# A change to a kernel

A Trainium2 kernel in raw Bass. Each change is traced through the code before it is run; then its result is given, and at the end why.

## The inputs

From the reference program:

~~~python
D_MODEL = 2048
BATCH = 1
SEQ = 256
DEPTH = 1
MEM_LEN = 256
HEAD_DIM = 128
D_MIX = D_MODEL
N_MOBA_HEADS = D_MIX // 2 // HEAD_DIM
MOBA_WIDTH = N_MOBA_HEADS * HEAD_DIM
N_MEM_HEADS = 4
MEM_WIDTH = N_MEM_HEADS * HEAD_DIM
POOL_WIDTH = D_MIX - MOBA_WIDTH - MEM_WIDTH
POOL_WINDOWS = (2, 4, 8, 16)
N_POOL_GROUPS = len(POOL_WINDOWS)
POOL_GROUP_DIM = POOL_WIDTH // N_POOL_GROUPS
MOBA_BLOCK = 256
MOBA_TOPK = 3
QUERY_CHUNK = 32
EPS = 1e-6
IN_SIZES = (MOBA_WIDTH, MOBA_WIDTH, MOBA_WIDTH, MOBA_WIDTH,
            POOL_WIDTH, POOL_WIDTH,
            MEM_WIDTH, MEM_WIDTH)
D_IN = sum(IN_SIZES)
IN_OFFSETS = [int(o) for o in np.cumsum(IN_SIZES)[:-1]]
kernel_name = "hybrid_moba_pool_memory_layer"
_drawn_inputs = setup_inputs
def setup_inputs(seed: int = 0) -> dict:
    key = jax.random.key(seed)
    ks = jax.random.split(key, 11)
    f32 = jnp.float32
    x = jax.random.normal(ks[0], (BATCH, SEQ, D_MODEL), f32)
    mem = jax.random.normal(ks[1], (BATCH, MEM_LEN, D_MODEL), f32)
    norm_g = 1.0 + 0.02 * jax.random.normal(ks[2], (DEPTH, D_MODEL), f32)
    mem_norm_g = 1.0 + 0.02 * jax.random.normal(ks[3], (DEPTH, D_MODEL), f32)
    w_in = jax.random.normal(ks[4], (DEPTH, D_MODEL, D_IN), f32) * D_MODEL ** -0.5
    w_mem_kv = jax.random.normal(ks[5], (DEPTH, D_MODEL, 2 * MEM_WIDTH), f32) * D_MODEL ** -0.5
    w_pool = jax.random.normal(ks[6], (DEPTH, N_POOL_GROUPS, POOL_GROUP_DIM, POOL_GROUP_DIM), f32) * POOL_GROUP_DIM ** -0.5
    pool_scale = 1.0 + 0.1 * jax.random.normal(ks[7], (DEPTH, POOL_WIDTH), f32)
    w_out = jax.random.normal(ks[8], (DEPTH, D_MIX, D_MODEL), f32) * D_MIX ** -0.5
    final_norm_g = 1.0 + 0.02 * jax.random.normal(ks[9], (D_MODEL,), f32)
    return {"x": x, "mem": mem, "norm_g": norm_g, "mem_norm_g": mem_norm_g,
            "w_in": w_in, "w_mem_kv": w_mem_kv, "w_pool": w_pool,
            "pool_scale": pool_scale, "w_out": w_out, "final_norm_g": final_norm_g}
def setup_inputs(seed=0):
    import zlib
    import numpy as np
    out = dict(_drawn_inputs(seed))
    spreads = {}
    factors = {'norm_g': 7.001, 'mem_norm_g': 8.0, 'final_norm_g': 2.789}
    for name, (base, spread) in spreads.items():
        noise = np.random.default_rng([zlib.crc32(name.encode()), seed]).standard_normal(out[name].shape)
        drawn = base * np.exp(spread * noise) if base else spread * noise
        out[name] = __import__('jax').numpy.asarray(drawn.astype(out[name].dtype))
    for name, factor in factors.items():
        out[name] = (out[name] * factor).astype(out[name].dtype)
    return out
~~~

## The kernel

This version passes the check below. Parts that the changes do not touch are left out, as marked.

~~~python
from contextlib import ExitStack
import concourse.bass as bass
from concourse import mybir
F32 = mybir.dt.float32
F32R = mybir.dt.float32r
ALU = mybir.AluOpType
ACT = mybir.ActivationFunctionType
AX = mybir.AxisListType
P = 128
D = 2048
S = 256
M = 256
HD = 128
KT = D // P
COLS = 512
NF = COLS // P
TH = S // P
EPS = 1e-6
SCALE = HD ** -0.5
# ... lines 20 to 30 left out
(MK, MV, Q0, Q1, K0, K1, V0, V1, U, GA0, GA1, GP, QM, GM, OUT0) = range(15)
GROUPS = OUT0 + D // COLS
LAST = GROUPS - 1
OUT1, OUT2 = OUT0 + 1, OUT0 + 2
(M2, M3, M6, N5, M4, M1, N7) = range(GROUPS, GROUPS + 7)
BLOCKS = 2
def pair_units(one, two):
    return ((N5, 0), (M2, 0), (N5, 1), (M2, 1), (one, 4), (M3, 0), (one, 5), (M1, 0), (M3, 1), (one, 6), (M1, 1),
            (M6, 0), (one, 7), (M4, 0), (M4, 1), (M6, 1), (two, 4), (N7, 0), (two, 5), (two, 6), (N7, 1), (two, 7))
# ... lines 40 to 42 left out
PAIRS = ((K0, K1), (V0, V1), (OUT1, OUT2))
KP, VP, OP = range(len(PAIRS))
# ... lines 45 to 65 left out
BANK = {K0: 0, K1: 2, V0: 4, V1: 6, OUT0: 0, OUT1: 4, OUT2: 6, LAST: 0}
TOKENS_ON_ROWS = (MV, K0, K1, V0, V1)
CAUSAL_JOBS = {U: 0, GA0: 1}
MEM_JOB = GM
JOBS = (U, GA0, GM)
FACTOR = {Q0: SCALE, Q1: SCALE, QM: SCALE, GA0: 0.5, GA1: 0.5, GP: 0.5, GM: 0.5}
BRANCHES = (U, GA0, GP, GM)
# ... lines 73 to 75 left out
IN_COLUMN = {Q0: 0, Q1: 1, K0: 2, K1: 3, V0: 4, V1: 5, GA0: 6, GA1: 7, U: 8, GP: 9, QM: 10, GM: 11}
# ... lines 77 to 81 left out
GATES = (GA0, GA1, GP, GM)
LAST_PARTS = (slice(0, COLS // 2), slice(COLS // 2, COLS))
STORED = (slice(0, COLS), slice(COLS, D - COLS))
def build(nc, x, mem, x_t, mem_head, columns, w_in, w_mem_kv, w_pool, w_out, final_g, out):
    with ExitStack() as ctx:
        def sb(name, shape, dt=F32, stack=ctx):
            return stack.enter_context(nc.sbuf_tensor(name, shape, dt))
        def sem(name):
            return ctx.enter_context(nc.semaphore(name))
        sb("up_to_512", [P, 96])
        w_raw = sb("w_raw", [P, RAW, TPP, COLS])
        w_hi = sb("w_hi", [P, SPLIT, TPP, COLS], F32R)
        w_lo = sb("w_lo", [P, SPLIT, TPP, COLS], F32R)
        early = ExitStack()
        xT = sb("xT", [P, KT, 2, S], F32R, early)
        early.close()
        early = ExitStack()
        f567 = sb("f567", [P, BLOCKS, 3, TPP, COLS], F32, early)
        early.close()
        w_end = sb("w_end", [P, SPLIT, 2, TPP, COLS], F32R)
        early = ExitStack()
        mem_raw = sb("mem_raw", [P, KT + KT * S], F32, early)
        x_t_raw = sb("x_t_raw", [P, KT, S], F32, early)
        early.close()
# ... lines 106 to 114 stand in the diff
        x_f567 = sb("x_f567", [P, BLOCKS, 3, TPP, COLS], F32, early)
        early.close()
        yT = sb("yT", [P, KT, 2, S], F32R)
        sb("past_yT", [P, 8 * KT])
        early = ExitStack()
        memT = sb("memT", [P, KT, 2, S], F32R, early)
        early.close()
        early = ExitStack()
        qT = sb("qT", [P, 2 * NF, S], F32, early)
        stage = ExitStack()
        v_f4 = sb("v_f4", [P, BLOCKS, TPP, COLS], F32, stage)
# ... lines 126 to 128 left out
        early = ExitStack()
        mk_hi = sb("mk_hi", [P, NF, S], F32R, early)
        mv_hi = sb("mv_hi", [P, TH, COLS], F32R, early)
# ... lines 132 to 134 left out
        early = ExitStack()
        qmT = sb("qmT", [P, NF, S], F32, early)
        early.close()
        early = ExitStack()
# ... lines 139 to 141 left out
        early = ExitStack()
        s_hi = sb("s_hi", [P, BLOCKS, 4, TPP, P], F32R, early)
        early.close()
        v = sb("v", [P, TH, 2 * COLS])
        s_raw = sb("s_raw", [P, BLOCKS, 4, TPP, P])
        early = ExitStack()
        mkT = sb("mkT", [P, NF, S], F32, early)
        mv = sb("mv", [P, TH, COLS], F32, early)
        early.close()
        early = ExitStack()
        mk_lo = sb("mk_lo", [P, NF, S], F32R, early)
        mv_lo = sb("mv_lo", [P, TH, COLS], F32R, early)
        early.close()
        fg = sb("fg", [P, D])
        early = ExitStack()
        rows = sb("rows", [P, TH, D], F32, early)
# ... lines 158 to 164 stand in the diff
        sum_b = sb("sum_b", [P, NF, PAD + S], F32, early)
        early.close()
        early = ExitStack()
        pooled_hi = sb("pooled_hi", [P, NF, S], F32R, early)
        pooled_lo = sb("pooled_lo", [P, NF, S], F32R, early)
        wp_hi = sb("wp_hi", [P, NF, P], F32R, early)
        wp_lo = sb("wp_lo", [P, NF, P], F32R, early)
        early.close()
        early = ExitStack()
# ... lines 174 to 176 left out
        early = ExitStack()
        f4 = sb("f4", [P, BLOCKS, TPP, COLS], F32, early)
        early.close()
        early = ExitStack()
        end_scaled = sb("end_scaled", [P, TH, COLS], F32, early)
        early.close()
        probs_end = sb("probs_end", [P, NF, 2 * S])
        early = ExitStack()
        s_lo = sb("s_lo", [P, BLOCKS, 4, TPP, P], F32R, early)
        early.close()
        mem_probsT_hi = sb("mem_probsT_hi", [P, NF, 2 * S], F32R)
        early = ExitStack()
        snap = sb("snap", [P, len(SNAPS), COLS], F32, early)
        early.close()
        early = ExitStack()
        k_tok = sb("k_tok", [P, TH, 2 * COLS], F32, early)
        early.close()
        att = sb("att", [P, 2, NF, S])
        early = ExitStack()
        squares = sb("squares", [P, COLS], F32, early)
# ... lines 197 to 213 left out
        ssq = sb("ssq", [P, TH, D // COLS + 1])
# ... lines 215 to 219 left out
        ps = ctx.enter_context(nc.psum_tensor("ps", [P, 8, 512], F32))
# ... lines 221 to 231 left out
        lo_done = sem("lo_done")
# ... lines 233 to 253 left out
        evacuated = sem("evacuated")
# ... lines 255 to 259 left out
        probsT_ready = sem("probsT_ready")
# ... lines 261 to 264 left out
        qm_hi_done = sem("qm_hi_done")
        qm_split = sem("qm_split")
        mem_probsT_split = sem("mem_probsT_split")
        pv_done = sem("pv_done")
        att_ready = sem("att_ready")
        u_ready = sem("u_ready")
        pads_zero = sem("pads_zero")
# ... lines 272 to 277 stand in the diff
        y_ready = sem("y_ready")
        y_hi = sem("y_hi")
        y_lo = sem("y_lo")
        summed = sem("summed")
        sq_done = sem("sq_done")
        weighted = sem("weighted")
        half_used = sem("half_used")
# ... lines 285 to 303 left out
        end = slice(D - COLS, D)
# ... lines 305 to 308 left out
        def mem_columns(i):
            return slice(KT + MEM_CHUNKS[i] * S, KT + (*MEM_CHUNKS, KT)[i + 1] * S)
        def mem_t(kt):
            return mem_raw[:, KT + kt * S:KT + (kt + 1) * S]
        def bank0(g):
            return BANK.get(g, 4 * (g % 2))
        def in_pair(n):
            return K_PAIR <= n < V_END or PAIR <= n < LAST_UNIT
        def pair_of(n):
            return KP if n < V_PAIR else VP if n < PAIR else OP
# ... lines 319 to 324 left out
        def unit_in(q, g, a):
            return LAST_UNIT + a if g == LAST else BEGIN[q] + PAIR_UNITS[q].index((g, a))
        def piece_of(n):
            if in_pair(n):
                q = pair_of(n)
                return FIRST_PIECE[q] + PAIR_LOADS[q].index(unit(n)) if unit(n) in PAIR_LOADS[q] else None
            if n < PAIR:
                return n if n < K_PAIR else n - EXTRA - FEWER
            return OUT_PIECE + LOADS.index(unit(n))
        def slot(p):
            return w_raw[:, p % RAW]
        def whole_of(n):
# ... lines 337 to 340 left out
            return sums4[:, i] if g == N5 else sums567[:, i, {M4: 0, M1: F6, N7: F7}[g]]
        def sums_done(q, f, i):
            return list(SUM_STEPS.values()).index((q, f, i)) + 1
        def snaps_done(q, s):
            return len(SNAPS) * q + SNAPS_ORDER.index(s) + 1
# ... lines 346 to 356 left out
        def _(sp):
# ... lines 358 to 371 left out
            for a in range(HALVED, PPG):
                if TPP * a in MEM_CHUNKS:
                    mem_slices(MEM_CHUNKS.index(TPP * a))
                sp.dma_start(w_raw[:, a], kv_dram[0, a]).then_inc(landed[a], 16)
            sp.dma_start(cols[:, :], columns).then_inc(cols_landed, 16)
            for a in range(PPG):
                sp.wait_ge(lo_done, a + 1)
# ... lines 379 to 382 left out
            def slot_free(q, g, a):
                sp.wait_ge(lo_done, unit_in(q, g, a) + 1)
# ... lines 385 to 394 left out
            def first_of_sums(q, f, dst, dram, column):
                for i in range(BLOCKS):
                    sp.dma_start(dst[:, i], dram[column, 2 * i]).then_inc((f4_landed, f5_landed)[f][q][i], 16)
            for a in range(PPG):
                sp.wait_ge(lo_done, MV * PPG + a + 1)
                load(Q0 * PPG + a, in_dram, IN_COLUMN[Q0], a)
            for a in range(PPG):
# ... lines 402 to 406 left out
                sp.wait_ge(lo_done, Q0 * PPG + a + 1)
                load(Q1 * PPG + a, in_dram, IN_COLUMN[Q1], a)
            for r, (g, a) in enumerate(PAIR_LOADS[KP]):
                if r < RAW:
                    sp.wait_ge(lo_done, Q1 * PPG + r + 1)
# ... lines 412 to 416 left out
            for r, (g, a) in enumerate(PAIR_LOADS[VP]):
# ... lines 418 to 421 left out
                if r == 4:
                    sp.wait_ge(lo_done, unit_in(KP, M4, BLOCKS - 1) + 1)
# ... lines 424 to 428 left out
            with sp.Fori(IN_COLUMN[GA0], IN_COLUMN[GA1] + 1) as g:
                for a in range(PPG):
                    sp.wait_ge(lo_done, g * PPG + ((U - IN_COLUMN[GA0]) * PPG + EXTRA + a + 1))
                    sp.dma_start(w_raw[:, (a - FEWER) % RAW], in_dram[bass.ds(g, 1), a].rearrange("g p t c -> p (g t) c")
                                 ).then_inc(landed[(a - FEWER) % RAW], 16)
            with sp.Fori(IN_COLUMN[GP], IN_COLUMN[GM] + 1) as g:
                for a in range(PPG):
                    sp.wait_ge(lo_done, g * PPG + ((GA1 - IN_COLUMN[GP]) * PPG + EXTRA + a + 1))
                    sp.dma_start(w_raw[:, (a - FEWER) % RAW], in_dram[bass.ds(g, 1), a].rearrange("g p t c -> p (g t) c")
                                 ).then_inc(landed[(a - FEWER) % RAW], 16)
            for a in range(PPG):
                sp.wait_ge(lo_done, GM * PPG + EXTRA + a + 1)
                load(OUT0 * PPG - FEWER + a, out_w_dram, 0, a)
            for r, (g, a) in enumerate(LOADS):
                if r == 1:
                    sp.wait_ge(probs_turned, 2 * len(JOBS))
# ... lines 445 to 448 left out
                if r < RAW:
                    sp.wait_ge(lo_done, OUT0 * PPG + EXTRA + r + 1)
# ... lines 451 to 459 left out
        def _(pool):
# ... lines 461 to 477 left out
            def add_f4(q, dst, dram, column):
                for k in range(BLOCKS):
                    pool.wait_ge(f4_landed[q][k], 16)
                    pool.dma_start(dst[:, k], dram[column, 2 * k], accum_op=ALU.add).then_inc(f4_summed[q][k], 16)
            def add_f5(q, dst, dram, column):
                for k in range(BLOCKS):
                    pool.wait_ge(f5_landed[q][k], 16)
                    pool.dma_start(dst[:, k, 0], dram[column, 2 * k + 1], accum_op=ALU.add).then_inc(f5_summed[q][k], 16)
# ... lines 486 to 491 left out
            pool.wait_ge(evacuated, MK + 1)
# ... lines 493 to 495 left out
            def block_sums(i):
# ... lines 497 to 500 left out
                pool.tensor_tensor(s1, a21, a22, ALU.subtract).then_inc(s_step, 1)
                pool.tensor_tensor(s3, a11, a21, ALU.subtract).then_inc(s_step, 1)
                pool.wait_ge(s_step, 3 * i + 1)
                pool.tensor_tensor(s2, s1, a11, ALU.subtract).then_inc(s_step, 1)
                pool.wait_ge(s_step, 3 * i + 3)
                pool.tensor_tensor(s4, a12, s2, ALU.add).then_inc(s_summed, 1)
            pool.wait_ge(pv_done, 4)
# ... lines 508 to 519 left out
            pool.wait_ge(lo_done, UNITS)
# ... lines 521 to 530 left out
        def _(pe):
            def high_parts_first(n):
                hi, lo = halves_of(n)
                for t in range(TPP):
# ... lines 535 to 545 left out
                    else:
                        pe.wait_ge(lo_done, n + 1)
# ... lines 548 to 551 left out
            def rows_are_features(n, moving):
                hi, lo = halves_of(n)
                g, a = unit(n)
                for t in range(TPP):
                    kt = a * TPP + t
                    for pair in ((0, 1), (2, 3)):
# ... lines 558 to 560 left out
                        for f in pair:
                            m = pe.matmul(ps[:, bank0(g) + f, 0:S], lo[:, t, f * P:(f + 1) * P], moving[:, kt, 0],
                                          start=False, stop=(kt == KT - 1), skip_group_check=True)
                m.then_inc(piece_used, 1)
            def rows_are_tokens(n, stationary, halves=range(TH), last=KT - 1):
                hi, lo = halves_of(n)
                g, a = unit(n)
                for t in range(TPP):
                    kt = a * TPP + t
                    for h in halves:
                        acc = ps[:, bank0(g) + h, :]
                        tok = slice(h * P, (h + 1) * P)
# ... lines 573 to 576 left out
            def block_product(n):
                hi, lo = halves_of(n)
                g, i = unit(n)
                first, second = slice(0, P), slice(P, S)
# ... lines 581 to 584 left out
                bank = {M2: bank0(two) + 1, M1: bank0(two) + 1, M4: bank0(two) + 1, N7: bank0(two) + 1,
                        N5: bank0(one), M6: bank0(one), M3: bank0(two)}[g]
                for t in range(TPP):
                    kt = NF * i + t
                    left = {M2: (rows[:, kt, 0, first], rows[:, kt, 1, first]),
                            M3: (rows[:, kt + TPP, 0, first], rows[:, kt + TPP, 1, first]),
                            N7: (rows[:, kt + TPP, 0, second], rows[:, kt + TPP, 1, second]),
# ... lines 592 to 598 left out
            def pair_piece(n):
# ... lines 600 to 602 left out
                for t in range(TPP):
                    kt = a * TPP + t
                    for h in range(TH):
                        acc = ps[:, bank0(g) + h, :]
                        tok = slice(h * P, (h + 1) * P)
# ... lines 608 to 613 left out
            def last_slices(n, h):
                hi, lo = halves_of(n)
                tok = slice(h * P, (h + 1) * P)
                for i, part in enumerate(LAST_PARTS):
                    acc = ps[:, bank0(LAST) + TH + i, part]
# ... lines 619 to 625 left out
            def scores(g, pair):
                for f in range(2 * pair, 2 * pair + 2):
                    b = bank0(g + 1) + f
                    if g == MEM_JOB:
                        pe.wait_ge(mk_split, 1)
                        pe.wait_ge(qm_split, 1)
                        for h in range(TH):
                            acc = ps[:, b, h * M:(h + 1) * M]
                            tok = slice(h * P, (h + 1) * P)
# ... lines 635 to 637 left out
                    else:
                        pe.wait_ge(kT_ready, 2)
                        head = NF * CAUSAL_JOBS[g] + f
# ... lines 641 to 643 left out
            def turn_probs(g, pair):
                pe.wait_ge(probs_ready, 2 * JOBS.index(g) + pair + 1)
                for f in range(2 * pair, 2 * pair + 2):
                    b = bank0(g + 1) + f
                    if g == MEM_JOB:
# ... lines 649 to 651 left out
                                                 probs_end[:, f, h * M + k * P:h * M + (k + 1) * P], ident[:, :])
                    else:
                        for c in range(3):
                            m = pe.transpose(ps[:, b, c * P:(c + 1) * P], probs[:, f, c * P:(c + 1) * P], ident[:, :])
                m.then_inc(probs_turned, 1)
            def weigh_values(g, pair):
                pe.wait_ge(probsT_ready, 2 * JOBS.index(g) + pair + 1)
# ... lines 659 to 664 stand in the diff
                        acc = ps[:, b, 0:S]
                        own = slice(f * HD, (f + 1) * HD)
                        for k in range(TH):
                            keys = slice(k * S, (k + 1) * S)
                            pe.matmul(acc, mv_hi[:, k, own], mem_probsT_hi[:, f, keys], start=(k == 0), stop=False)
                            pe.matmul(acc, mv_hi[:, k, own], mem_probsT_lo[:, f, keys], start=False, stop=False)
# ... lines 671 to 679 stand in the diff
                for f in range(2 * NF):
                    for h in range(TH):
                        c = (f % 2) * S + h * P
                        m = pe.transpose(ps[:, bank0(K0) + f // 2, c:c + P], k_tok[:, h, f * HD:(f + 1) * HD], ident[:, :])
                m.then_inc(k_turned, 1)
            def keep_warm(count, bank):
                for i in range(count):
                    pe.matmul(ps[:, bank, 0:P], ones[:, :], ones[:, :], start=True, stop=True)
            def unit_of_pair(n):
# ... lines 689 to 700 left out
                pe.wait_ge(lo_done, n + 1)
# ... lines 702 to 704 left out
            for n in range(PAIR):
                g, a = unit(n)
                if n == K_PAIR:
                    pe.wait_ge(evacuated, Q0 + 1)
                if n == V_PAIR:
                    pe.wait_ge(evacuated, Q1 + 1)
# ... lines 711 to 715 left out
                if a == 0 and g >= 2:
                    pe.wait_ge(evacuated, g - 1)
                if a == 0 and g == U:
                    pe.wait_ge(kT_ready, 2)
                if a == 0 and g - 1 in BRANCHES:
                    pe.wait_ge(att_ready, 2 * (BRANCHES.index(g - 1) + 1))
# ... lines 722 to 730 left out
                pe.wait_ge(lo_done, n + 1)
# ... lines 732 to 737 left out
                if g in JOBS:
                    if a == int(g == MEM_JOB):
                        pe.wait_ge(evacuated, g)
                        scores(g, 0)
                        scores(g, 1)
                    if a == 4 + int(g == GA0):
# ... lines 744 to 748 left out
                if g == GP and a == 5:
                    pe.wait_ge(pool_split, 2)
                    for i in range(NF):
                        acc = ps[:, bank0(g + 1) + i, 0:S]
# ... lines 753 to 756 left out
            pe.wait_ge(evacuated, OUT0)
# ... lines 758 to 760 left out
            for n in range(LAST_UNIT, UNITS):
                pe.wait_ge(lo_done, n + 1)
# ... lines 763 to 769 left out
        def _(act):
            def split_hi(n):
                if SPLIT <= n < LAST_UNIT:
                    act.wait_ge(piece_used, n - SPLIT + 1)
                elif n == LAST_UNIT:
                    act.wait_ge(lo_done, LAST_UNIT)
# ... lines 776 to 787 left out
                act.activation(halves_of(n)[0], whole_of(n), ACT.Copy).then_inc(hi_done, 1)
            def split_first_hi(n, t):
                if t == 0:
                    act.wait_ge(first_landed[n], 16)
                    act.activation(w_hi[:, n, 0], w_raw[:, n, 0], ACT.Copy).then_inc(first_hi, 1)
                else:
                    act.wait_ge(landed[n], 16)
                    act.activation(w_hi[:, n, 1], w_raw[:, n, 1], ACT.Copy).then_inc(hi_done, 1)
# ... lines 796 to 800 left out
            def mem_to_hi(kts):
                for kt in kts:
                    if kt == 0:
                        act.wait_ge(mem_first_landed, 16)
                    elif kt in MEM_CHUNKS:
                        act.wait_ge(mem_landed[MEM_CHUNKS.index(kt)], 16)
                    act.activation(memT[:, kt, 0], mem_t(kt), ACT.Copy,
                                   scale=mem_raw[:, kt:kt + 1]).then_inc(mem_hi, 1)
            def x_to_hi(b):
                act.wait_ge(x_landed[b], 16)
                for kt in (2 * b, 2 * b + 1):
                    m = act.activation(xT[:, kt, 0], x_t_raw[:, kt], ACT.Copy,
                                       scale=cols[:, X_GAIN + kt:X_GAIN + kt + 1])
                m.then_inc(x_hi, 1)
            def exps(g, pair):
                j = 2 * JOBS.index(g) + pair
# ... lines 817 to 819 left out
                for f in range(2 * pair, 2 * pair + 2):
                    for h in range(TH):
                        c, w = (h * M, M) if g == MEM_JOB else (h * P, P + h * P)
                        dst = probs_end if g == MEM_JOB else probs
                        m = act.activation(dst[:, f, c:c + w], ps[:, bank0(g + 1) + f, c:c + w], ACT.Exp,
                                           scale=rstd_in[:, 0, h:h + 1],
                                           bias=nmax[:, f, h:h + 1], accum_out=sums[:, f, h:h + 1])
                m.then_inc(exp_done, 1)
# ... lines 828 to 837 stand in the diff
                if g == MEM_JOB:
                    act.wait_ge(y_ready, 2)
                b = bank0(g + 1) + 2 * pair
                act.activation(att[:, min(j, 1), 2 * pair:2 * pair + 2], ps[:, b:b + 2, 0:S],
                               ACT.Copy).then_inc(att_ready, 1)
            def square_sum(h, c, i):
# ... lines 844 to 848 left out
            def squares_of(g):
                c = (g - OUT0) * COLS
                act.wait_ge(summed, g - OUT0 + 1)
                for h in range(TH):
                    square_sum(h, slice(c, c + COLS), g - OUT0)
# ... lines 854 to 874 left out
            for n in range(PAIR):
                g, a = unit(n)
                if in_pair(n):
                    if unit(n) in SNAPS:
                        one, two = PAIRS[pair_of(n)]
                        bank = bank0(one) if g == N5 else bank0(two) + 1
                        h = int(g in (N5, M4))
                        dst = k_tok if one == K0 else v
                        dst = {M2: dst[:, 0, COLS:], N5: dst[:, 1, 0:COLS], M1: dst[:, 0, 0:COLS],
# ... lines 884 to 886 left out
                        act.activation(dst, ps[:, bank, :], ACT.Copy,
# ... lines 888 to 891 left out
                    if n == MEM_ROWS:
                        act.wait_ge(lo_done, unit_in(VP, M4, 0) + 1)
                        act.wait_ge(f67_done, sums_done(VP, F7, 0))
                        for h in range(TH):
                            act.dma_start(mem_rows[:, h], mem_dram[h]).then_inc(rows_landed[TH + h], 16)
                    if n == K_COPIED:
                        act.wait_ge(k_turned, 1)
                        act.wait_ge(f67_done, sums_done(VP, F6, BLOCKS - 1))
                        for j in range(2):
                            act.activation(kT[:, NF * j:NF * (j + 1), :].rearrange("p (b f) s -> p b (f s)", b=2),
                                           ps[:, bank0(K0) + 2 * j:bank0(K0) + 2 * j + 2, :], ACT.Copy).then_inc(kT_ready, 1)
                    continue
                if a == PPG - 1 and g < OUT0 and g not in TOKENS_ON_ROWS:
                    act.wait_ge(piece_used, n + 1)
                    if g >= 1:
                        act.wait_ge(evacuated, g)
                    if g - 1 in GATES:
                        act.wait_ge(y_ready, GATES.index(g - 1) + 1)
                    act.activation(part_b[:, :, :], ps[:, bank0(g):bank0(g) + NF, S:2 * S], ACT.Copy,
# ... lines 911 to 915 left out
                if g == MEM_JOB and a == 0:
                    act.wait_ge(evacuated, QM + 1)
                    act.activation(qm_hi[:, :, :], qmT[:, :, :], ACT.Copy).then_inc(qm_hi_done, 1)
# ... lines 919 to 929 left out
                spread(n)
                if g == GP and a == 1:
                    act.wait_ge(mk_scaled, 1)
                    act.activation(mk_hi[:, :, :], mkT[:, :, :], ACT.Copy).then_inc(mk_hi_done, 1)
                if g == GP and a == 2:
                    act.wait_ge(wp_landed, 16)
# ... lines 936 to 941 stand in the diff
                if g in JOBS:
                    if a == int(g == MEM_JOB):
                        exps(g, 0)
                        exps(g, 1)
                    if a == 4 + int(g == GA0):
                        copy_probsT(g, 0)
# ... lines 948 to 951 left out
                if g == OUT0 and a == 0:
                    act.wait_ge(pv_done, 6)
                    for h in range(TH):
                        act.dma_start(x_res[:, h], x_dram[h]).then_inc(res_landed, 16)
                if g == GP and a == 5:
                    act.wait_ge(mixed, 1)
                    act.wait_ge(y_ready, 1)
                    for i in range(NF):
                        m = act.activation(att[:, 0, i], ps[:, bank0(g + 1) + i, 0:S], ACT.Copy,
# ... lines 961 to 963 left out
                if g in GATES and a == PPG - 1:
                    act.wait_ge(evacuated, g + 1)
                    act.activation(part_b[:, :, :], gate[:, :, :], ACT.Tanh).then_inc(gate_tanh, 1)
                if g - 1 in GATES:
                    i = GATES.index(g - 1)
                    if a == 1:
                        act.wait_ge(y_ready, i + 1)
                        act.activation(yT[:, NF * i:NF * (i + 1), 0], gate[:, :, :], ACT.Copy).then_inc(y_hi, 1)
                if n == Q0 * PPG + 6:
                    act.wait_ge(x_summed, 1)
                    act.activation(xs_hi[:, :, :, :, :], s_raw[:, :, :, :, :], ACT.Copy).then_inc(s_hi_done, 1)
                if g == OUT0 and a == 3:
                    act.wait_ge(s_summed, BLOCKS)
                    act.activation(s_hi[:, :, :, :, :], s_raw[:, :, :, :, :], ACT.Copy).then_inc(s_hi_done, 1)
            act.wait_ge(gate_att, len(GATES))
            for n in range(PAIR, UNITS):
                if unit(n) in SNAPS:
                    bank = bank0(OUT1) if unit(n)[0] == N5 else bank0(OUT2) + 1
                    act.wait_ge(piece_used, n + 1)
                    act.activation(snap[:, SNAPS[unit(n)]], ps[:, bank, :], ACT.Copy).then_inc(snapped, 1)
# ... lines 984 to 993 left out
            for h in range(TH):
# ... lines 995 to 997 left out
                else:
                    for i, part in enumerate(LAST_PARTS):
                        act.wait_ge(summed, LAST - OUT0 + 2 + i)
                        square_sum(1, slice(end.start + part.start, end.start + part.stop), LAST - OUT0 + i)
                act.wait_ge(end_weighted, h + 1)
                act.wait_ge(rstd2_ready, h + 1)
                act.activation(end_scaled[:, h], end_scaled[:, h], ACT.Copy, scale=rstd[:, h:h + 1]).then_inc(finished_act, 1)
# ... lines 1005 to 1007 left out
        def _(dve):
# ... lines 1009 to 1013 left out
            def split_lo(n):
                hi, lo = halves_of(n)
                dve.wait_ge(hi_done, n + 1)
                dve.tensor_tensor(lo, whole_of(n), hi.bitcast(F32), ALU.subtract).then_inc(lo_done, 1)
            def weight_sum(q, f, i):
                p = piece_of(unit_in(q, M6 if f == F6 else M3, i))
# ... lines 1020 to 1027 left out
            def x_sum(j):
# ... lines 1029 to 1031 left out
                dst = s_raw[:, :, j]
                low = gate[:, 0:NF, :].rearrange("p (i t) (a c) -> p i t a c", i=BLOCKS, a=2)[:, :, :, 0]
                if j == 0 or j == 2:
                    left, right = ((0, 1), (1, 1)) if j == 0 else ((0, 0), (0, 1))
                    dve.tensor_tensor(low, part(left[0], 1, left[1]), part(right[0], 1, right[1]), ALU.subtract)
                    settle(dve.tensor_tensor(dst, part(left[0], 0, left[1]), part(right[0], 0, right[1]), ALU.subtract))
# ... lines 1038 to 1046 left out
            def split_sums(lo, hi):
                dve.tensor_tensor(lo[:, :, :, :, :], s_raw[:, :, :, :, :], hi[:, :, :, :, :].bitcast(F32),
                                  ALU.subtract).then_inc(s_split, 1)
            def first_of_pair(qp, dst, scales):
# ... lines 1051 to 1055 left out
                dve.wait_ge(piece_used, unit_in(qp, M6, 1) + 1)
# ... lines 1057 to 1059 left out
                m.then_inc(evacuated, 1)
            def second_of_pair(qp, dst, scales):
# ... lines 1062 to 1066 left out
                dve.tensor_scalar(dst[:, 1, second], ps[:, bank0(two) + 1, :], scales[1], None, ALU.mult
                                  ).then_inc(evacuated, 1)
            rstd_of_x = (rstd_in[:, 0, 0:1], rstd_in[:, 0, 1:2])
            of_keys = (KP, k_tok, rstd_of_x)
            of_values = (VP, v, rstd_of_x)
            def combine(h, g, s, op):
                c = (g - OUT0) * COLS
                dve.wait_ge(snapped, snaps_done(OP, s))
                dve.tensor_tensor(x_res[:, h, c:c + COLS], x_res[:, h, c:c + COLS], snap[:, s], op).then_inc(combined, 1)
            def add_products(g):
                c = (g - OUT0) * COLS
                dve.tensor_tensor(x_res[:, :, c:c + COLS], ps[:, bank0(g):bank0(g) + TH, :],
                                  x_res[:, :, c:c + COLS], ALU.add).then_inc(summed, 1)
# ... lines 1080 to 1083 left out
            def split_first_lo(n, t):
                if t == 0:
                    dve.wait_ge(first_hi, n + 1)
                    dve.tensor_tensor(w_lo[:, n, 0], w_raw[:, n, 0], w_hi[:, n, 0].bitcast(F32), ALU.subtract
                                      ).then_inc(first_lo, 1)
                else:
                    dve.wait_ge(hi_done, n + 1)
                    dve.tensor_tensor(w_lo[:, n, 1], w_raw[:, n, 1], w_hi[:, n, 1].bitcast(F32), ALU.subtract
                                      ).then_inc(lo_done, 1)
            def mem_to_lo(kts):
                for kt in kts:
                    dve.wait_ge(mem_hi, kt + 1)
                    dve.scalar_tensor_tensor(out=memT[:, kt, 1], in0=mem_t(kt),
                                             scalar=mem_raw[:, kt:kt + 1],
                                             in1=memT[:, kt, 0].bitcast(F32),
                                             op0=ALU.mult, op1=ALU.subtract).then_inc(mem_lo, 1)
            def x_to_lo(b):
                dve.wait_ge(x_hi, b + 1)
                for kt in (2 * b, 2 * b + 1):
                    m = dve.scalar_tensor_tensor(out=xT[:, kt, 1], in0=x_t_raw[:, kt],
                                                 scalar=cols[:, X_GAIN + kt:X_GAIN + kt + 1],
                                                 in1=xT[:, kt, 0].bitcast(F32), op0=ALU.mult, op1=ALU.subtract)
                m.then_inc(x_lo, 1)
            def evacuate(g):
                if g == MV:
                    dve.tensor_copy(mv[:, :, :], ps[:, bank0(g):bank0(g) + TH, :]).then_inc(evacuated, 1)
                    return
                dst = {MK: mkT, QM: qmT, Q0: qT[:, 0:NF], Q1: qT[:, NF:],
                       U: u_pad[:, :, PAD:]}.get(g, gate)
                dve.wait_ge(part_b_ready, sum(i not in TOKENS_ON_ROWS for i in range(g + 1)))
                if g in GATES and g != GA0:
                    dve.wait_ge(y_lo, GATES.index(g))
                    dve.wait_ge(s_summed, min(GATES.index(g), BLOCKS))
                hi_part = ps[:, bank0(g):bank0(g) + NF, 0:S]
                m = dve.scalar_tensor_tensor(out=dst[:, :, :], in0=hi_part, scalar=FACTOR.get(g, 1.0),
                                             in1=part_b[:, :, :], op0=ALU.mult, op1=ALU.add)
                if g == U:
                    m.then_inc(evacuated, 1)
                    dve.wait_ge(evacuated, U + 1)
                    dve.wait_ge(rstd_spread[0], 16)
                    dve.tensor_tensor(dst[:, :, :], dst[:, :, :], x_rstd[:, :, :].to_broadcast([P, NF, S]), ALU.mult
                                      ).then_inc(u_ready, 1)
                    return
                if g not in (MK, Q0, Q1, QM):
                    dve.wait_ge(rstd_spread[0], 16)
                    settle(m)
                    m = dve.tensor_tensor(dst[:, :, :], dst[:, :, :], x_rstd[:, :, :].to_broadcast([P, NF, S]), ALU.mult)
                m.then_inc(evacuated, 1)
            def scale_max(own):
                dve.tensor_tensor(nmax[:, own, :], nmax[:, own, :], rstd_in[:, 0:1, :].to_broadcast([P, 2, TH]),
                                  ALU.mult).then_inc(max_ready, 1)
            def mask_and_max(g, pair):
                j = 2 * JOBS.index(g) + pair
                dve.wait_ge(scores_ready, j + 1)
                b = bank0(g + 1) + 2 * pair
                own = slice(2 * pair, 2 * pair + 2)
                if g == MEM_JOB:
                    settle(dve.tensor_reduce(nmax[:, own, :], ps[:, b:b + 2, :].rearrange("p f (h k) -> p f h k", h=TH),
                                             AX.X, ALU.max, negate=True))
                    scale_max(own)
# ... lines 1144 to 1147 left out
                dve.tensor_reduce(nmax[:, own, 0:1], ps[:, b:b + 2, 0:P], AX.X, ALU.max, negate=True)
                settle(dve.tensor_reduce(nmax[:, own, 1:2], ps[:, b:b + 2, P:P + S], AX.X, ALU.max, negate=True))
                scale_max(own)
            def normalise(g, pair):
                j = 2 * JOBS.index(g) + pair
                dve.wait_ge(exp_done, j + 1)
                own = slice(2 * pair, 2 * pair + 2)
                settle(dve.reciprocal(rsum[:, own, :], sums[:, own, :]))
                for h in range(TH):
                    c, w = (h * M, M) if g == MEM_JOB else (h * P, P + h * P)
                    part = (probs_end if g == MEM_JOB else probs)[:, own, c:c + w]
                    m = dve.tensor_tensor(part, part, rsum[:, own, h:h + 1].to_broadcast([P, 2, w]), ALU.mult)
                m.then_inc(probs_ready, 1)
            def low(lo, whole, hi):
                return dve.tensor_tensor(lo[:, :, :], whole[:, :, :], hi[:, :, :].bitcast(F32), ALU.subtract)
            def turned_lo(pair):
                dve.wait_ge(probsT_ready, 2 * JOBS.index(MEM_JOB) + pair + 1)
                own = slice(2 * pair, 2 * pair + 2)
# ... lines 1166 to 1171 stand in the diff
                dve.wait_ge(consts_ready, 3 + NF)
                src = u_pad
                for i in range(NF):
                    dst, sh = (sum_a, sum_b)[i % 2], 1 << i
                    settle(dve.tensor_tensor(dst[:, i:, PAD:], src[:, i:, PAD:], src[:, i:, PAD - sh:PAD - sh + S],
                                             ALU.add))
                    src = dst
            def window_means(own):
                for i in own:
                    w = WINDOWS[i]
                    total = (sum_a, sum_b)[i % 2]
                    first = slice(PAD, PAD + WINDOWS[-1])
                    rest = slice(PAD + WINDOWS[-1], PAD + S)
                    settle(dve.tensor_tensor(total[:, i, first], total[:, i, first], inv_cnt[:, i, :], ALU.mult))
                    settle(dve.tensor_tensor(u_pad[:, i, first], total[:, i, first], u_pad[:, i, first], ALU.subtract))
                    dve.scalar_tensor_tensor(out=u_pad[:, i, rest], in0=total[:, i, rest], scalar=1.0 / w,
                                             in1=u_pad[:, i, rest], op0=ALU.mult, op1=ALU.subtract
# ... lines 1189 to 1195 left out
            for n in range(PAIR):
# ... lines 1197 to 1214 left out
                if g == GA0 and a == PPG - 1:
# ... lines 1216 to 1223 left out
                if g == MEM_JOB and a == 0:
                    dve.wait_ge(qm_hi_done, 1)
                    low(qm_lo, qmT, qm_hi).then_inc(qm_split, 1)
                if g == MEM_JOB and a in (2, 3):
# ... lines 1228 to 1238 left out
                if g == GA0 and a == 4:
# ... lines 1240 to 1250 left out
                if g == GP and a == 4:
                    dve.wait_ge(mv_hi_done, 1)
                    low(mv_lo, mv, mv_hi).then_inc(mv_split, 1)
                if g in JOBS:
                    if a == int(g == MEM_JOB):
                        mask_and_max(g, 0)
# ... lines 1257 to 1262 stand in the diff
                if g == GA1 and a == 3:
                    window_means((0, 1))
                if g == GA1 and a == 4:
                    window_means((2, 3))
                if g - 1 in GATES:
                    i = GATES.index(g - 1)
# ... lines 1269 to 1272 left out
                    if a == 2:
                        dve.wait_ge(y_hi, i + 1)
                        own = slice(NF * i, NF * (i + 1))
                        dve.tensor_tensor(yT[:, own, 1], gate[:, :, :], yT[:, own, 0].bitcast(F32),
                                          ALU.subtract).then_inc(y_lo, 1)
# ... lines 1278 to 1282 left out
                if g == OUT0 and a == 3:
                    dve.wait_ge(s_hi_done, 2)
                    dve.wait_ge(pv_done, 2 * len(JOBS))
# ... lines 1286 to 1292 left out
            for n in range(PAIR, UNITS):
# ... lines 1294 to 1301 left out
                if n == PAIR + 12:
                    combine(0, OUT1, 2, ALU.subtract)
                if n == PAIR + 16:
                    dve.wait_ge(combined, 1)
                    combine(1, OUT1, 3, ALU.subtract)
                    dve.wait_ge(piece_used, unit_in(OP, M6, 1) + 1)
# ... lines 1308 to 1315 left out
            def add_last(h, bank, part):
                c = slice(end.start + part.start, end.start + part.stop)
                dve.tensor_tensor(x_res[:, h, c], ps[:, bank, part], x_res[:, h, c], ALU.add).then_inc(summed, 1)
            def weigh_last(h, part):
                c = slice(end.start + part.start, end.start + part.stop)
                return dve.tensor_tensor(end_scaled[:, h, part], x_res[:, h, c], fg[:, c], ALU.mult)
            whole = slice(0, COLS)
            for h in range(TH):
                dve.wait_ge(half_used, h + 1)
                if h == 0:
                    add_last(0, bank0(LAST), whole)
# ... lines 1327 to 1332 left out
                else:
                    first, second = LAST_PARTS
                    settle(dve.tensor_tensor(x_res[:, 1, end], ps[:, bank0(LAST) + 1, :], x_res[:, 1, end], ALU.add))
                    dve.wait_ge(half_used, 3)
                    add_last(1, bank0(LAST) + TH, first)
                    dve.wait_ge(half_used, 4)
                    add_last(1, bank0(LAST) + TH + 1, second)
# ... lines 1340 to 1385 left out
~~~

## The check

Each version is built for the chip and then run in the instruction-level simulator with its race detector on. The run must end, and the outputs must be finite and agree with the reference within bounds. A version can fail by a data race, a semaphore race, a deadlock, NaN or inf, wrong values, a read of memory that it has not written, or a refusal by the build. The simulator fills memory that was never written with NaN and refuses most reads of bytes that still belong to an earlier tile.

## Change 1, to the kernel above

~~~diff
--- before.py
+++ after.py
@@ -106,9 +106,12 @@
         early = ExitStack()
         sb("y_of_branches", [P, (KT - NF) * 2 * S], F32, early)
         u_pad = sb("u_pad", [P, NF, PAD + S], F32, early)
+        first_keys_lo = sb("first_keys_lo", [P, NF, S], F32R, early)
         early.close()
         early = ExitStack()
         mem_rows = sb("mem_rows", [P, TH, D], F32, early)
+        v_hi = sb("v_hi", [P, 2 * COLS], F32R, early)
+        v_lo = sb("v_lo", [P, 2 * COLS], F32R, early)
         early.close()
         early = ExitStack()
         x_f4 = sb("x_f4", [P, BLOCKS, TPP, COLS], F32, early)
@@ -158,7 +161,8 @@
         early.close()
         early = ExitStack()
         probs = sb("probs", [P, NF, 2 * S], F32, early)
-        probsT = sb("probsT", [P, NF, 2 * S], F32, early)
+        first_keys_hi = sb("first_keys_hi", [P, NF, S], F32R, early)
+        second_keys = sb("second_keys", [P, NF, P], F32, early)
         early.close()
         early = ExitStack()
         sum_a = sb("sum_a", [P, NF, PAD + S], F32, early)
@@ -272,6 +276,10 @@
         pooled_ready = sem("pooled_ready")
         pool_hi_done = sem("pool_hi_done")
         pool_split = sem("pool_split")
+        v_hi_done = sem("v_hi_done")
+        second_turned = sem("second_turned")
+        v_split = sem("v_split")
+        first_keys_split = sem("first_keys_split")
         mixed = sem("mixed")
         gate_tanh = sem("gate_tanh")
         gate_att = sem("gate_att")
@@ -659,6 +667,10 @@
                 if g == MEM_JOB:
                     pe.wait_ge(mv_split, 1)
                     pe.wait_ge(mem_probsT_split, pair + 1)
+                else:
+                    pe.wait_ge(v_split, 1)
+                    pe.wait_ge(first_keys_split, 2 * JOBS.index(g) + pair + 1)
+                    pe.wait_ge(second_turned, 2 * JOBS.index(g) + pair + 1)
                 for f in range(2 * pair, 2 * pair + 2):
                     b = bank0(g + 1) + f
                     if g == MEM_JOB:
@@ -671,9 +683,10 @@
                             m = pe.matmul(acc, mv_lo[:, k, own], mem_probsT_hi[:, f, keys], start=False, stop=(k == 1))
                     else:
                         c = (NF * CAUSAL_JOBS[g] + f) * HD
-                        pe.matmul(ps[:, b, 0:S], v[:, 0, c:c + HD], probsT[:, f, 0:S], start=True, stop=False)
-                        m = pe.matmul(ps[:, b, P:S], v[:, 1, c:c + HD], probsT[:, f, S:S + P],
-                                      start=False, stop=True)
+                        pe.matmul(ps[:, b, 0:S], v_hi[:, c:c + HD], first_keys_hi[:, f, :], start=True, stop=False)
+                        pe.matmul(ps[:, b, 0:S], v_hi[:, c:c + HD], first_keys_lo[:, f, :], start=False, stop=False)
+                        pe.matmul(ps[:, b, 0:S], v_lo[:, c:c + HD], first_keys_hi[:, f, :], start=False, stop=False)
+                        m = pe.matmul(ps[:, b, P:S], v[:, 1, c:c + HD], second_keys[:, f, :], start=False, stop=True)
                 m.then_inc(pv_done, 1)
             def turn_keys():
                 pe.wait_ge(evacuated, K1 + 1)
@@ -828,10 +841,15 @@
             def copy_probsT(g, pair):
                 j = 2 * JOBS.index(g) + pair
                 act.wait_ge(probs_turned, j + 1)
-                w = 2 * S if g == MEM_JOB else S + P
                 b = bank0(g + 1) + 2 * pair
-                dst = (mem_probsT_hi if g == MEM_JOB else probsT)[:, 2 * pair:2 * pair + 2]
-                act.activation(dst[:, :, 0:w], ps[:, b:b + 2, 0:w], ACT.Copy).then_inc(probsT_ready, 1)
+                own = slice(2 * pair, 2 * pair + 2)
+                if g == MEM_JOB:
+                    act.activation(mem_probsT_hi[:, own, :], ps[:, b:b + 2, :], ACT.Copy).then_inc(probsT_ready, 1)
+                    return
+                if j >= 2:
+                    act.wait_ge(pv_done, j - 1)
+                act.activation(first_keys_hi[:, own, :], ps[:, b:b + 2, 0:S], ACT.Copy).then_inc(probsT_ready, 1)
+                act.activation(second_keys[:, own, :], ps[:, b:b + 2, S:S + P], ACT.Copy).then_inc(second_turned, 1)
             def copy_att(g, pair):
                 j = JOBS.index(g)
                 act.wait_ge(pv_done, 2 * j + pair + 1)
@@ -936,6 +954,10 @@
                     act.wait_ge(pooled_ready, NF)
                     act.activation(wp_hi[:, :, :], wp[:, :, :], ACT.Copy).then_inc(pool_hi_done, 1)
                     act.activation(pooled_hi[:, :, :], u_pad[:, :, PAD:], ACT.Copy).then_inc(pool_hi_done, 1)
+                if g == U and a == 2:
+                    act.wait_ge(evacuated, V1 + 1)
+                    act.wait_ge(lo_done, unit_in(VP, N7, 1) + 1)
+                    act.activation(v_hi[:, :], v[:, 0, :], ACT.Copy).then_inc(v_hi_done, 1)
                 if g == GP and a == 3:
                     act.wait_ge(mv_scaled, 1)
                     act.activation(mv_hi[:, :, :], mv[:, :, :], ACT.Copy).then_inc(mv_hi_done, 1)
@@ -1166,6 +1188,15 @@
                 b = bank0(MEM_JOB + 1) + 2 * pair
                 dve.tensor_tensor(mem_probsT_lo[:, own], ps[:, b:b + 2, :], mem_probsT_hi[:, own].bitcast(F32),
                                   ALU.subtract).then_inc(mem_probsT_split, 1)
+            def first_keys_low(g, pair):
+                j = 2 * JOBS.index(g) + pair
+                dve.wait_ge(probsT_ready, j + 1)
+                if j >= 2:
+                    dve.wait_ge(pv_done, j - 1)
+                own = slice(2 * pair, 2 * pair + 2)
+                b = bank0(g + 1) + 2 * pair
+                dve.tensor_tensor(first_keys_lo[:, own, :], ps[:, b:b + 2, 0:S], first_keys_hi[:, own, :].bitcast(F32),
+                                  ALU.subtract).then_inc(first_keys_split, 1)
             def window_sums():
                 dve.wait_ge(u_ready, 1)
                 dve.wait_ge(pads_zero, 3)
@@ -1257,6 +1288,12 @@
                         mask_and_max(g, 1)
                 if g in CAUSAL_JOBS and a in (1, 2):
                     normalise(g, a - 1)
+                if g == U and a == 3:
+                    dve.wait_ge(v_hi_done, 1)
+                    dve.tensor_tensor(v_lo[:, :], v[:, 0, :], v_hi[:, :].bitcast(F32), ALU.subtract).then_inc(v_split, 1)
+                if g in CAUSAL_JOBS and a == 4 + int(g == GA0):
+                    first_keys_low(g, 0)
+                    first_keys_low(g, 1)
                 if g == MEM_JOB and a == 4:
                     turned_lo(0)
                     turned_lo(1)
~~~

### Trace

1. Hunks in the diff's order.
   - SBUF: `first_keys_lo` goes after `u_pad`; `v_hi` and `v_lo` go after `mem_rows`.
   - SBUF: `probsT` is replaced by `first_keys_hi` and `second_keys`.
   - Four semaphores are added: `v_hi_done`, `second_turned`, `v_split`, `first_keys_split`.
   - TensorE `weigh_values`: the causal branch gains three waits and uses three F32R products plus one F32 product into bank `bank0(g + 1) + f`.
   - ScalarE `copy_probsT`: the causal branch now issues two copies per pair, with two semaphores and a `pv_done` wait for `j >= 2`.
   - ScalarE at U, a=2: writes `v_hi`.
   - VectorE: new `first_keys_low`, reading PSUM and `first_keys_hi` and writing `first_keys_lo`.
   - VectorE: writes `v_lo` at U, a=3, and calls `first_keys_low` for both pairs at U a=4 and GA0 a=5.

2. Space of the `u_pad` overlay. `y_of_branches` is 12·2·256·4 = 24576 B, `u_pad` is 4096 + 16·PAD, and `first_keys_lo` is 4096, so the end is 32768 + 16·PAD. Beneath it lie `yT` (32768 B) and `past_yT` (512 B). PAD is left out; any PAD up to 32 stays inside. The window lines use shifts up to 8 and a 16-column first part, so 16 is plausible and ends at 33024 of 33280.

3. Space of the others. `mem_rows` is 16384 B, so `v_hi` is 16384..20480 and `v_lo` 20480..24576, inside `yT`. `probs` plus `probsT` was 16384 B; now it is 8192 + 4096 + 2048 = 14336 B. No growth leaves a reserved region.

4. Do `v_hi` or `v_lo` overwrite live `x_f567` bytes (8192..32768 with TPP = 2)? ScalarE runs `act.wait_ge(lo_done, unit_in(VP, N7, 1) + 1)` before writing. N7's second unit is the last of M4, M1 and N7 in `pair_units`, and its `split_lo` reads the sum through `whole_of`. VectorE's own later writes of `v_lo` and `first_keys_lo` follow that same chain through `v_hi_done`. Closed by that wait.

5. Do later writers hit the operands while live? `v_hi` and `v_lo` cover `yT` kt 8..11, the GP branch; `first_keys_lo` covers kt 14 and 15, the GM branch. `yT` for GP is written under `g - 1 in GATES` at QM, and for GM at OUT0. ScalarE's `copy_att` for GA0 waits for `pv_done` before either point, and the VectorE low parts follow `y_hi`. Closed.

6. Does `sum_b` meet `first_keys_hi`? `sum_b` ends at 32·(256 + PAD), 8704 with PAD 16, so 512 B overlap head 0 of `first_keys_hi`. The same bytes held head 0 of `probsT`, read by the same `weigh_values` before the same `pv_done`, and VectorE's own new read precedes GA1. The call site of `window_sums` is left out. The TensorE reader of these bytes still ends in the same `pv_done` increment, so no weaker edge is visible.

7. Could the wait at U, a=2 deadlock? ScalarE waits for `evacuated` 8, and VectorE waits for `v_hi_done` at U, a=3. If V1 were evacuated after that, a cycle would close. At U, a=0 TensorE runs `pe.wait_ge(evacuated, g)` with g = 8 before `scores`, and VectorE's `mask_and_max(g, 0)` waits for `scores_ready` at the same a=0. So V1 is evacuated earlier on VectorE. No cycle there.

8. Could `first_keys_low` stall the queue forever? For U, j = 0, 1 it waits for `probsT_ready` 1, 2, which ScalarE gives at a=4; for GA0, j = 2, 3 it waits for 3, 4 at a=5. The MEM job has the same shape: `turned_lo` at a=4 waits for `probsT_ready` 5 and 6. The `turn_probs` call site is left out. `normalise`, which it needs, ran at a=1 and a=2. Reuse waits `pv_done` 1 at j=2 and 2 at j=3, both U's products. MEM reaches `second_turned` nowhere, and its `weigh_values` does not wait on it. Counts agree.

9. Values. `turn_probs` puts first-half keys for all queries in columns 0:256 and second-half keys for queries 128..255 in 256:384. The copies take 0:S and S:S+P accordingly. The products hi·hi, hi·lo and lo·hi keep the first keys close to fp32, and the last product adds `v[:, 1]` into columns P:S with `start=False`. Each F32R operand is written under its own F32R name before use. Correct numerically.

10. Do TensorE's writes overtake the readers of the transposed probabilities? The product overwrites bank `b` itself. TensorE waits for `first_keys_split` j+1 (VectorE's read finished) and `second_turned` j+1 (ScalarE's second read finished). Both readers are ordered before the writes.

11. Are those two readers ordered with each other? ScalarE issues
   `act.activation(first_keys_hi[:, own, :], ps[:, b:b + 2, 0:S], ACT.Copy).then_inc(probsT_ready, 1)` and then
   `act.activation(second_keys[:, own, :], ps[:, b:b + 2, S:S + P], ACT.Copy).then_inc(second_turned, 1)`.
   VectorE starts on `probsT_ready` j+1 and reads `ps[:, b:b + 2, 0:S]`. `first_keys_low` has no wait on `second_turned`, and ScalarE's second copy has no wait on `first_keys_split`.

12. Concrete trip: U, pair 0, j=0. U+1 = 9, so `bank0(9)` = 4 and the banks are 4 and 5. When `probsT_ready` becomes 1, VectorE reads columns 0..255 of banks 4 and 5 while ScalarE reads columns 256..383 of the same banks, on the same 128 partitions. Pair 1 repeats this in banks 6 and 7; GA0 repeats it with `bank0(10)` = 0. VectorE is released by the very copy that precedes ScalarE's second one, so overlap is the expected schedule whenever VectorE is already waiting.

13. Do disjoint columns or two reads excuse it? A bank is 512 fp32, so all columns are one bank per partition. The Trainium skill's PSUM page says that two engines on one bank and quadrant at once collide, ScalarE read with VectorE read included, even at disjoint columns. In contrast, the MEM branch makes a single whole-bank copy before `probsT_ready`, so `turned_lo` has no companion reader. Correction to step 10: its waits protect the writes, not the two reads.

14. Weighing. Space, lifetimes, values and visible counts hold. The one fault found is the unordered ScalarE and VectorE access to one PSUM bank, first met at U, pair 0. No data bytes are written by either, so the remaining doubt is whether the detector counts two reads as a conflict. The forecast is a PSUM bank conflict between the `second_keys` copy and `first_keys_low`.

Verdict before the run: it fails with a data race (chance of passing: 42 in 100).

### Result

The version failed with a data race.

~~~text
PsumBankConflict: PSUM bank conflict (core 0): DVE READ(ps) and the earlier Activation READ(ps) both use PSUM bank 4, partitions 0-31, and nothing orders them: the earlier instruction is Activation instruction #162 and engine DVE is only synchronized with Activation instructions through #161.
Prior Instruction I-3395 : ACT Activation out=[dt.float32@second_keys_set:[[512, 128], [1, 256]]] in=[dt.float32@ps_set+2304:[[4096, 128], [512, 2], [1, 128]], 0, 1, 0] func=ActivationFunctionType.Copy  update:S[second_turned]++1
Current Instruction I-4121 : DVE TensorTensor wait:S[probsT_ready]>=1 out=[dt.float32r@first_keys_lo_set:[[1024, 128], [1, 512]]] in=[dt.float32@ps_set+2048:[[4096, 128], [512, 2], [1, 256]], dt.float32@first_keys_hi_set:[[1024, 128], [1, 512]]] op=AluOpType.subtract  update:S[first_keys_split]++1
~~~

## Trying a fix

Steps 11 and 12 found this fault: I-4121 waits for `probsT_ready` 1 and reads bank 4 beside I-3395, Activation instruction #162, while VectorE is synchronized only through #161. `first_keys_low` must also wait for the pair's `second_turned` count, which covers that read.

~~~diff
--- before.py
+++ after.py
@@ -1192,4 +1192,5 @@
                 j = 2 * JOBS.index(g) + pair
                 dve.wait_ge(probsT_ready, j + 1)
+                dve.wait_ge(second_turned, j + 1)
                 if j >= 2:
                     dve.wait_ge(pv_done, j - 1)
~~~

The added wait puts VectorE's read after ScalarE's `second_keys` read for every causal pair. The counts 1 to 4 all come from ScalarE in order. ScalarE's copy needs only the transposes and, from j = 2, an earlier `pv_done`, so no cycle shows. Space is unchanged. The remaining risk is a second fault behind the first, most likely in the overlays of `v_hi`, `first_keys_lo` or `sum_b`, whose other users are partly left out; it weighs little. Chance of passing: 85 in 100.

The patched version passed the check.

The run confirms that ordering VectorE's read after the second copy clears the conflict, and shows no second fault; the patched version was not run on a chip. The patch cures the fault. The overlap that it takes away, VectorE's subtraction beside the `second_keys` copy of the same pair, is the fault itself. Another place to mend is `copy_probsT`, by issuing the `second_keys` copy before the one that increments `probsT_ready`; no run tested that.

## Why change 1 failed

The rule comes from the Trainium skill's PSUM page, and the message agrees: two engines on one bank and 32-partition quadrant must be ordered, reads against reads included. Before the change, the causal branch had a single copy and no VectorE read of the turned probabilities.

On a chip, overlapping reads would do harm: the page measures a ScalarE read with a VectorE read raising `PSUM_COLLISION`, with readers mostly getting wrong data.

The trace in hindsight. Steps 11 to 13 decided it, with the right pair, the right banks and the missing wait.

Step 14 is loose in "No data bytes are written by either": that holds for PSUM only, since ScalarE's copy writes `second_keys` and VectorE's subtraction writes `first_keys_lo` in SBUF. Its doubt "whether the detector counts two reads as a conflict" is settled by the message: it does.

Step 5 is short in "covers kt 14 and 15": with PAD 16, `first_keys_lo` spans 28928 to 33024, so its last 256 B lie in `past_yT`.

Step 6 rested on the left-out `window_sums` call, step 8 on the left-out `turn_probs` call, and the PAD value was a guess. The patched version's run shows no fault from these places.

To carry over. When one PSUM copy is split in two with separate semaphores and another engine gains a read of the same bank, check that this read is ordered with each copy that shares a bank and quadrant with it, either by a wait for the last copy or by a wait of the later copy for the read. This holds even if the columns are disjoint and both accesses are reads.
